# A change to a kernel

A Trainium2 kernel in raw Bass. Each change is traced through the code before it is run; then its result is given, and at the end why.

## The inputs

From the reference program:

~~~python
D_MODEL = 1024
BATCH = 1
SEQ = 512
DEPTH = 2
GRID_W = 64
CTX_LEN = 256
N_MIXERS = 2
N_FNET_LAYERS = (DEPTH + 1) // 2
N_RWKV_LAYERS = DEPTH // 2
N_VRES_LAYERS = N_RWKV_LAYERS - 1
FNET_GROUPS = 4
FNET_GROUP_DIM = D_MODEL // FNET_GROUPS
HEAD_SIZE = 64
N_HEADS = D_MODEL // HEAD_SIZE
D_DECAY_LORA = 64
D_AAA_LORA = 64
D_MV_LORA = 32
D_GATE_LORA = 128
N_DIRS = 2
N_EXPERTS = 16
D_EXPERT = 1024
CAPACITY_FACTOR = 2
NORM_EPS = 1e-6
LNX_EPS = 64e-5
CHUNK = 128
D_MIX = D_MODEL
GMLP_HEADS = 4
GMLP_HEAD_DIM = 64
GMLP_W = GMLP_HEADS * GMLP_HEAD_DIM
SSD_HEADS = 6
SSD_HEAD_DIM = 64
SSD_W = SSD_HEADS * SSD_HEAD_DIM
SSD_GROUPS = 2
SSD_STATE = 64
SSD_CONV = 4
SSD_XBC = SSD_W + 2 * SSD_GROUPS * SSD_STATE
MLA_HEADS = 6
MLA_NOPE = 64
MLA_ROPE = 32
MLA_V = 64
MLA_W = MLA_HEADS * MLA_V
MLA_Q_RANK = 384
MLA_KV_RANK = 256
ROPE_BASE = 10000.0
D_FF = 4 * D_MODEL
EPS = 1e-6
IN_WIDTHS = (2 * GMLP_W, SSD_W, SSD_XBC, SSD_HEADS, MLA_Q_RANK, MLA_KV_RANK, MLA_ROPE)
def setup_inputs(seed=0):
    out = dict(first_inputs(seed))
    for name, value in second_inputs(seed + 1).items():
        if name != "x":
            out[name + "_2"] = value
    return out
def setup_inputs(seed=0):
    import zlib
    import numpy as np
    out = dict(_drawn_inputs(seed))
    spreads = {}
    factors = {'ada_b': 3.055,
     'fnet_bo': 8.0,
     'rw_w1': 3.51,
     'rw_w2': 3.481,
     'rw_lnx_b': 8.0,
     'gmlp_v_norm_g_2': 8.0,
     'gmlp_b_s_2': 8.0,
     'ssd_conv_b_2': 2.832,
     'ssd_norm_g_2': 4.084,
     'mla_q_norm_g_2': 8.0,
     'mla_kv_norm_g_2': 8.0,
     'final_norm_g_2': 2.816}
    for name, (base, spread) in spreads.items():
        noise = np.random.default_rng([zlib.crc32(name.encode()), seed]).standard_normal(out[name].shape)
        drawn = base * np.exp(spread * noise) if base else spread * noise
        out[name] = __import__('jax').numpy.asarray(drawn.astype(out[name].dtype))
    for name, factor in factors.items():
        out[name] = (out[name] * factor).astype(out[name].dtype)
    return out
~~~

## The kernel

This version passes the check below. Parts that the changes do not touch are left out, as marked.

~~~python
import math
from contextlib import ExitStack
import numpy as np
import concourse.bass as bass
from concourse import mybir
F32 = mybir.dt.float32
F32R = mybir.dt.float32r
ALU = mybir.AluOpType
ACT = mybir.ActivationFunctionType
AX = mybir.AxisListType.X
P = 128
D = 1024
KT = D // P
TX, TC = 512, 256
TA = TX + TC
SEGS = ((0, TX), (TX, TC))
XSEG = ((0, TX),)
NE = 16
CAPX, CAPC = 2 * TX // NE, 2 * TC // NE
# ... lines 20 to 22 left out
NCHX, NCHC = TX // CH, TC // CH
NCH = NCHX + NCHC
# ... lines 25 to 30 stand in the diff
    for name, n in (
        ("norm_g", 32), ("fnet_bo", 8), ("mix", 48), ("w0", 16), ("a0", 16), ("kk", 8), ("ka", 8), ("rk", 8),
        ("lnw", 8), ("lnb", 8), ("final_g", 8), ("nmix", 16), ("nmlp", 16), ("fin2", 8), ("ada_b", 96),
        ("convw", 40), ("convb", 10), ("ssdg", 6), ("qg", 6), ("kvg", 4), ("ssdd", 6), ("c", 16), ("iop", 2), ("selc", 2),
    ):
        at[name] = off
        off += n
    return at, off
VEC, NVEC = vec_layout()
def weight_plan(a):
    plan = []
    def cols(name, src, width=256):
# ... lines 43 to 52 stand in the diff
                    plan.append((f"w{nm}{i}.{e}.{r}.{n}",
                                 a[f"moe_w{nm}"][i, e, 512 * r:512 * r + 512, 512 * n:512 * n + 512]))
        for e in range(NE):
            part("g", e)
            if e:
# ... lines 58 to 71 stand in the diff
    plan.append(("a2", a["a2cat"]))
    cols("wk", a["rw_wk"][0])
    cols("wv", a["rw_wv"][0])
    cols("wr", a["rw_wr"][0])
    plan.append(("g1", a["rw_g1"][0]))
    plan.append(("g2", a["rw_g2"][0]))
# ... lines 78 to 95 left out
        for half in range(2):
# ... lines 97 to 103 left out
def build(nc, a, out, table):
    marks = {}
    ctx = ExitStack()
    with ctx:
        def sb(name, shape):
            return ctx.enter_context(nc.sbuf_tensor(name, shape, F32))
        def semaphore(name):
            return ctx.enter_context(nc.semaphore(name))
# ... lines 112 to 116 left out
        H, H_r = both("H", [P, KT, TA])
        ring, ring_r = both("ring", [P, NSLOT, SLOT])
        vec = sb("vec", [P, NVEC])
        ident = sb("ident", [P, P])
        ones = sb("ones", [P, P])
        bones = sb("bones", [P, P])
# ... lines 123 to 132 stand in the diff
        dram = {s: nc.dram_tensor(f"st_{s}", (P, KT, TA), F32).ap() for s in STREAMS}
        def S(off, *dims, of=scr):
            n = int(np.prod(dims))
            assert off + n <= SCRW, (off, dims)
            t = of[:, off:off + n]
            if len(dims) == 2:
                return t.rearrange("p (a b) -> p a b", b=dims[1])
            if len(dims) == 3:
                return t.rearrange("p (a b c) -> p a b c", b=dims[1], c=dims[2])
            if len(dims) == 4:
                return t.rearrange("p (a b c d) -> p a b c d", b=dims[1], c=dims[2], d=dims[3])
            return t
        sems = {
            "T": semaphore("tensor_done"), "V": semaphore("vector_done"),
            "A": semaphore("scalar_done"), "G": semaphore("pool_done"),
            "const": semaphore("constants_loaded"), "out": semaphore("output_stored"),
        }
        for i in range(NSLOT):
            sems[f"slot{i}"] = semaphore(f"weight_slot_{i}_loaded")
        for i in range(5):
            sems[f"st{i}"] = semaphore(f"stage_tile_{i}_stored_by_pool")
            sems[f"sa{i}"] = semaphore(f"stage_tile_{i}_stored_by_scalar")
# ... lines 155 to 160 stand in the diff
        waited = {}
        def did(e, ins, name=None, by=1):
            count[e] += by
            if name is not None:
                assert name not in marks, name
                marks[name] = (e, count[e])
        def at(step):
            e, v = table.get(step, ("T", 1)) if not table else table[step]
            return sems[e], v
        def later(eng, step):
            e, v = table.get(step, ("T", 1)) if not table else table[step]
            fresh = waited.get((eng.engine, e), 0) < v
            if fresh:
                waited[eng.engine, e] = v
            return fresh
        def own(eng, e):
            waited[eng.engine, e] = count[e]
            return sems[e], count[e]
# ... lines 179 to 186 left out
        def bank(pe, key):
            b = nbank[0] % 8
            nbank[0] += 1
            if owner[b] is not None:
                if later(pe, "free." + owner[b]):
                    pe.wait_ge(*at("free." + owner[b]))
            owner[b] = key
            marks["bank." + key] = ("bank", b)
            return ps[:, b, :]
        def tile(eng, key):
            if later(eng, key):
                eng.wait_ge(*at(key))
            return ps[:, table["bank." + key][1] if table else 0, :]
        plan = weight_plan(a)
        place = {name: (i % NSLOT, src.shape if src is not None else None) for i, (name, src) in enumerate(plan)}
        def weight(pe, name, of=ring):
            if later(pe, "w." + name):
                pe.wait_ge(*at("w." + name))
# ... lines 205 to 210 stand in the diff
            def load(dst, src, name):
                did("const", sp.dma_start(dst, src).then_inc(inputs_in, 16), by=16)
            load(vec[:, :], a["vecs"], "c")
# ... lines 214 to 220 left out
            for i, (name, src) in enumerate(plan):
                if STOP is not None and not table.get("wf." + name) and table:
                    break
                if src is None:
                    continue
                if i >= NSLOT:
                    if later(sp, "wf." + plan[i - NSLOT][0]):
                        sp.wait_ge(*at("wf." + plan[i - NSLOT][0]))
                rows, cols = src.shape
# ... lines 230 to 235 stand in the diff
            sp.wait_ge(sems["out"], 16)
        V, A_, T_, G_ = "V", "A", "T", "G"
        def col(name, i):
            return vec[:, VEC[name] + i:VEC[name] + i + 1]
        NEXT = {"moe0": "n1", "post": "m1", "moe1": "fg", "wout0": "n30", "mlp0": "n21", "wout1": "n31", "mlp1": "end"}
        EARLY = list(NEXT.values()) if STOP is None else list(NEXT.values())[:-1]
        def residual_scalar(act, tag, segs, norm, tiles=range(KT)):
            w = sum(s[1] for s in segs)
            for m in tiles if norm in EARLY else ():
                if later(act, f"{tag}.x{m}"):
                    act.wait_ge(*at(f"{tag}.x{m}"))
                did(A_, act.activation(H[:, m, 0:w], X[:, m, 0:w], ACT.Square).then_inc(scalar_done, 1), f"{norm}.sq{m}")
        def norm_sum(dve, norm, k, w):
# ... lines 249 to 251 left out
                dve.wait_ge(*at(f"{norm}.sq0"))
            did(V, dve.tensor_tensor(H[:, 0, 0:w], H[:, 0, 0:w], H[:, k, 0:w], ALU.add).then_inc(vector_done, 1))
# ... lines 254 to 275 stand in the diff
            for s0, sn in segs:
                b = bank(pe, f"{tag}.ss{s0}")
                did(T_, pe.matmul(b[:, 0:sn], ones[:, :], H[:, 0, s0:s0 + sn], start=True, stop=True).then_inc(tensor_done, 1), f"{tag}.ss{s0}")
        def norm_vector(dve, tag, segs, gain, shift):
            w = sum(s[1] for s in segs)
            rs = small_rs
            for k in range(1, KT) if tag not in EARLY else ():
                norm_sum(dve, tag, k, w)
            for step in [f"free.{tag}.ss{s0}" for s0, _ in segs]:
# ... lines 285 to 290 stand in the diff
                    did(V, dve.scalar_tensor_tensor(H[:, k, s0:s0 + sn], X[:, k, s0:s0 + sn], gain(i, k),
# ... lines 292 to 350 stand in the diff
                    b = bank(pe, f"{tag}.{m}.{s0}")
                    for k in range(kt):
                        if later(pe, ready(k)):
                            pe.wait_ge(*at(ready(k)))
                        ins = pe.matmul(b[:, 0:sn], w[:, k, (m % 2) * P:(m % 2) * P + P], rhs(k, s0, sn),
                                        start=k == 0, stop=k == kt - 1)
# ... lines 357 to 364 stand in the diff
                    x = X[:, m, s0:s0 + sn]
# ... lines 366 to 372 stand in the diff
                    norm_sum(dve, norm, m - 1, w)
            if norm in EARLY and KT - 1 in tiles:
                norm_sum(dve, norm, KT - 1, w)
# ... lines 376 to 412 stand in the diff
                    t = tile(dve, f"f1.{tt}.{g}")
                    did(V, dve.tensor_copy(Z[:, tt, g, :], t).then_inc(vector_done, 1), f"free.f1.{tt}.{g}")
            for s0, sn in (SEGS[1], SEGS[0]):
                for d in range(KT):
# ... lines 417 to 429 stand in the diff
        HDC = S(18432, 256)
# ... lines 431 to 451 left out
        def experts_tensor(pe, i, gather, spread):
# ... lines 453 to 475 left out
            def turn(e):
                if later(pe, f"hd{i}.{e}"):
                    pe.wait_ge(*at(f"hd{i}.{e}"))
                b = bank(pe, f"hx{i}.{e}")
                for f in range(4):
                    ins = pe.transpose(b[:, f * P:f * P + P], HDX[:, f * P:f * P + P], ident[:, :])
                did(T_, ins.then_inc(tensor_done, 1), f"hx{i}.{e}")
                if i == 0:
                    b = bank(pe, f"hc{i}.{e}")
                    for f in range(2):
                        ins = pe.transpose(b[:, f * P:f * P + P], HDC[:, f * P:f * P + P], ident[:, :])
                    did(T_, ins.then_inc(tensor_done, 1), f"hc{i}.{e}")
# ... lines 488 to 492 left out
            for e in range(NE):
                xs = XS((e // 4) % 2)
                def first(nm):
# ... lines 496 to 569 left out
        def moe_tensor(pe, i):
            segs = moe_segs(i)
# ... lines 572 to 582 left out
            for tt in range(ntt):
                for half in range(2):
                    b = bank(pe, f"ht{i}.{tt}.{half}")
                    for k in range(4):
                        ins = pe.transpose(b[:, k * P:k * P + P], H[:, 4 * half + k, tt * P:tt * P + P], ident[:, :])
                    did(T_, ins.then_inc(tensor_done, 1), f"ht{i}.{tt}.{half}")
            if later(pe, f"aff{i}"):
                pe.wait_ge(*at(f"aff{i}"))
            for n, (s0, sn) in enumerate(segs):
                b = bank(pe, f"at{i}.{s0}")
# ... lines 593 to 598 stand in the diff
            for tt in range(ntt):
# ... lines 600 to 629 left out
            for m in range(KT):
                for s0, sn in segs:
# ... lines 632 to 637 left out
                    did(T_, ins.then_inc(tensor_done, 1), f"mo{i}.{m}.{s0}")
        def moe_scalar(act, i):
# ... lines 640 to 643 left out
            for tt in range(ntt):
                for half in range(2):
                    t = tile(act, f"ht{i}.{tt}.{half}")
                    did(A_, act.activation(HT[:, tt, 512 * half:512 * half + 512], t, ACT.Copy).then_inc(scalar_done, 1), f"free.ht{i}.{tt}.{half}")
# ... lines 648 to 653 stand in the diff
                    t = tile(act, f"ab{i}.{pre}{j}")
# ... lines 655 to 657 left out
                    did(A_, act.activation(AB[:, n % 2, 0:w], t[:, 0:w], ACT.Copy).then_inc(scalar_done, 1), f"free.ab{i}.{pre}{j}")
            experts_scalar(act, i, spread)
            residual_scalar(act, f"mo{i}", moe_segs(i), NEXT[f"moe{i}"])
        def moe_vector(dve, i):
            segs = moe_segs(i)
# ... lines 663 to 672 left out
            did(V, dve.tensor_reduce(MX[:, 0:ntt], AFF[:, 0:ntt, :], AX, ALU.add).then_inc(vector_done, 1))
# ... lines 674 to 676 left out
            did(V, dve.tensor_tensor(AFF[:, 0:ntt, :], AFF[:, 0:ntt, :],
                                     MX[:, 0:ntt].unsqueeze(2).to_broadcast([P, ntt, NE]), ALU.mult).then_inc(vector_done, 1), f"aff{i}")
# ... lines 679 to 690 left out
            for s0, sn in segs:
                did(V, dve.tensor_tensor_scan(RANK[:, s0:s0 + sn], ones[0:NE, 0:1].to_broadcast([NE, sn]),
                                              WORK[:, s0:s0 + sn], 0.0, ALU.mult, ALU.add).then_inc(vector_done, 1))
# ... lines 694 to 696 left out
            did(V, dve.tensor_scalar(POSM[:, 0:w], RANK[:, 0:w], -1.0, None, ALU.add).then_inc(vector_done, 1), f"posm{i}")
# ... lines 698 to 700 left out
            def onehot(q):
# ... lines 702 to 704 left out
                for tt in range(ntt):
                    c = CAPX if tt < 4 else CAPC
                    did(V, dve.tensor_tensor(
                        GM[:, tt, 0:4 * c].rearrange("p (e c) -> p e c", c=c),
                        iota[:, 0:c].unsqueeze(1).to_broadcast([P, 4, c]),
                        POST[:, tt, 4 * q:4 * q + 4].unsqueeze(2).to_broadcast([P, 4, c]), ALU.is_equal).then_inc(vector_done, 1))
# ... lines 711 to 726 left out
            def spread(part):
                for n, pre, j in spread_items(i, part):
                    sn, sm = (TX, SMX) if pre == "" else (TC, SMC)
                    t = tile(dve, f"pb{i}.{pre}{j}")
                    if later(dve, f"free.ab{i}.{pre}{j}"):
                        dve.wait_ge(*at(f"free.ab{i}.{pre}{j}"))
# ... lines 733 to 739 stand in the diff
            for r in (0, 32):
                did("aux", pool.dma_start(sel[r:r + NE, :, :], a["sel"].rearrange("e (j p) -> e j p", p=P)).then_inc(constants_in, 16), f"sel{i}" if r else None, by=16)
# ... lines 742 to 1013 left out
        EP, EN, EM, CS = (take_scr(512) for _ in range(4))
# ... lines 1015 to 1121 left out
        def wkv_vector(dve):
# ... lines 1123 to 1131 left out
            def scan(u, d, c, img, first):
# ... lines 1133 to 1135 left out
                cs, lw = (CS, ld[:, 4, :]) if d == 0 else (CS[:, ::-1], ld[:, 4, ::-1])
# ... lines 1137 to 1323 left out
        def post_pool(pool):
            for m in range(KT):
# ... lines 1326 to 1330 left out
                if later(pool, f"free.bo.{m}"):
                    pool.wait_ge(*at(f"free.bo.{m}"))
                did(G_, pool.tensor_tensor(YC, YC, BV, ALU.add).then_inc(pool_done, 1))
                pool.wait_ge(*own(pool, G_))
                did(G_, pool.tensor_tensor(YA[:, m, :], YC, PL[m % 4][:, 4, :], ALU.mult).then_inc(pool_done, 1), f"yo.{m}")
        def post_vector(dve):
            def centre(m):
# ... lines 1338 to 1342 left out
                did(V, dve.scalar_tensor_tensor(YC, t, -1.0 / 64, YA[:, m, :], ALU.mult, ALU.add).then_inc(vector_done, 1), f"free.mu.{m}")
                t = tile(dve, f"bo.{m}")
                did(V, dve.tensor_tensor(BV, t, PL[m % 4][:, 3, :], ALU.mult).then_inc(vector_done, 1), f"free.bo.{m}")
            def bonus(m):
                if later(dve, f"pl.{m}"):
                    dve.wait_ge(*at(f"pl.{m}"))
                if m >= 2:
                    if later(dve, f"bo.{m - 2}"):
                        dve.wait_ge(*at(f"bo.{m - 2}"))
                pl = PL[m % 4]
                did(V, dve.tensor_tensor(pl[:, 1, :], pl[:, 1, :], pl[:, 2, :], ALU.add).then_inc(vector_done, 1))
# ... lines 1354 to 1359 left out
            for m in range(KT):
# ... lines 1361 to 1366 left out
                    dve.wait_ge(*at(f"free.va.{m}"))
# ... lines 1368 to 1374 stand in the diff
                    did(f"sa{m % 4}", act.dma_start(PL[m % 4][:, n, :], dram[s][:, m, 0:TX]).then_inc(sems[f"sa{m % 4}"], 16), by=16)
# ... lines 1376 to 1383 left out
            def root(m):
# ... lines 1385 to 1388 left out
                did(A_, act.activation(PW[m % 2][3], t, ACT.Sqrt, bias=eps[:, 1:2], scale=1.0 / 64).then_inc(scalar_done, 1), f"free.va.{m}")
# ... lines 1390 to 1393 left out
            for m in range(KT):
# ... lines 1395 to 1399 left out
                did(A_, act.activation(YC, YC, ACT.Identity, bias=col("lnb", m), scale=col("lnw", m)).then_inc(scalar_done, 1), f"yn.{m}")
# ... lines 1401 to 1407 left out
        def post_tensor(pe):
            def one(key, src, after=None):
                b = bank(pe, key)
                if after:
                    if later(pe, after):
                        pe.wait_ge(*at(after))
# ... lines 1414 to 1421 left out
            linear_tensor(pe, "wo", "wo", lambda k, s0, sn: YA[:, k, s0:s0 + sn], XSEG, lambda k: f"yo.{k}")
# ... lines 1423 to 1442 left out
        def mla_tensor(pe, l):
# ... lines 1444 to 1520 left out
            def turn(n):
                h, i = ORDER[n]
                if later(pe, f"{t0}pn{n}"):
                    pe.wait_ge(*at(f"{t0}pn{n}"))
                b = bank(pe, f"{t0}pt{n}")
                for j in range(i + 1):
                    ins = pe.transpose(b[:, j * P:j * P + P], PB[:, n % 2, j * P:j * P + P], ident[:, :])
                did(T_, ins.then_inc(tensor_done, 1), f"{t0}pt{n}")
# ... lines 1529 to 2059 left out
        def mlp_scalar(act, l):
# ... lines 2061 to 2074 left out
            for j, (half, kind, i, n, name) in enumerate(slots):
                if kind == 1:
# ... lines 2077 to 2082 left out
                    for f in (16 * half + 2 * i, 16 * half + 2 * i + 1):
                        if later(act, f"{t0}rl{f}"):
                            act.wait_ge(*at(f"{t0}rl{f}"))
                        if half and f == 16:
                            if later(act, f"wf.{slots[15][4]}"):
                                act.wait_ge(*at(f"wf.{slots[15][4]}"))
                        did(A_, act.activation(HBH[:, f % 16, :], RL[:, f % 2, :], ACT.Copy).then_inc(scalar_done, 1), f"{t0}hbh{f}")
# ... lines 2090 to 2093 left out
        def mlp_vector(dve, l):
            t0 = f"i{l}."
            slots = mlp_slots(l)
            def low_weights(j):
# ... lines 2098 to 2101 left out
                did(V, dve.tensor_tensor(ring_r[:, at_slot, :], ring[:, at_slot, :], WHI[j % 2].bitcast(F32), ALU.subtract).then_inc(vector_done, 1), f"ws.{name}")
            low_weights(0)
            for k in range(KT):
                if later(dve, f"{t0}hh{k}"):
                    dve.wait_ge(*at(f"{t0}hh{k}"))
                did(V, dve.tensor_tensor(H_r[:, k, 0:TX], H[:, k, 0:TX], HHI[:, k, :].bitcast(F32), ALU.subtract).then_inc(vector_done, 1), f"{t0}hl{k}")
            low_weights(1)
            for j, (half, kind, i, n, name) in enumerate(slots):
                if kind == 1:
                    for f in (16 * half + 2 * i, 16 * half + 2 * i + 1):
                        if later(dve, f"free.{t0}m1.{f}"):
                            dve.wait_ge(*at(f"free.{t0}m1.{f}"))
# ... lines 2114 to 2119 left out
                elif i == 3:
                    residual_vector(dve, f"{t0}m2{half}", XSEG, None, NEXT[f"mlp{l}"] if half else None,
                                    range(4 * n, 4 * n + 4))
# ... lines 2123 to 2129 stand in the diff
            return names + ["end"]
# ... lines 2131 to 2145 stand in the diff
                elif st == "fnet":
                    fnet_tensor(pe)
                elif st[:3] == "moe":
                    moe_tensor(pe, int(st[3]))
                elif st == "rw":
# ... lines 2151 to 2161 left out
                elif st[:4] == "wout":
                    l = int(st[4])
                    linear_tensor(pe, f"wo{l}", f"i{l}.wout", lambda k, s0, sn: MIX[:, k, s0:s0 + sn], XSEG,
# ... lines 2165 to 2171 stand in the diff
            did(V, dve.memset(csil[:, :, :], 0.0).then_inc(vector_done, 1))
# ... lines 2173 to 2175 left out
            did(V, dve.memset(eps[:, 2:3], 1e-12).then_inc(vector_done, 1), "eps")
            if later(dve, "const"):
# ... lines 2178 to 2189 stand in the diff
                    for k in range(KT):
                        did(V, dve.tensor_copy(X[:, k, 0:TX], H[:, k, 0:TX]).then_inc(vector_done, 1))
                elif st[:2] == "n2":
                    norm_vector(dve, st, XSEG, vgain("nmix", int(st[2])), False)
                elif st[:2] == "n3":
                    norm_vector(dve, st, XSEG, vgain("nmlp", int(st[2])), False)
                elif st == "end":
                    if STOP is None:
                        norm_vector(dve, st, XSEG, vgain("fin2", 0), False)
                    else:
                        if later(dve, "end.sq7"):
                            dve.wait_ge(*at("end.sq7"))
                        did(V, dve.tensor_copy(small[:, 0:1], small[:, 1:2]).then_inc(vector_done, 1), "end.sum")
                        if later(dve, "end.ss0"):
                            dve.wait_ge(*at("end.ss0"))
                        did(V, dve.tensor_copy(H[:, :, 0:TX], X[:, :, 0:TX]).then_inc(vector_done, 1))
# ... lines 2206 to 2221 left out
                    ssd_vector(dve, int(st[3]))
                elif st[:4] == "wout":
# ... lines 2224 to 2230 stand in the diff
        def _(act):
            if later(act, "const"):
                act.wait_ge(*at("const"))
            if later(act, "eps"):
                act.wait_ge(*at("eps"))
# ... lines 2236 to 2247 stand in the diff
                    moe_scalar(act, int(st[3]))
                elif st == "rw":
                    rw_scalar(act)
                elif st == "wkv":
# ... lines 2252 to 2259 left out
                    ssd_scalar(act, int(st[3]))
                elif st[:4] == "wout":
# ... lines 2262 to 2268 stand in the diff
        def _(pool):
            for st in stages():
                if st[:3] == "moe":
                    moe_pool(pool, int(st[3]))
                elif st == "rw":
# ... lines 2274 to 2276 left out
                elif st == "post":
                    post_pool(pool)
                elif st[:3] == "mla":
                    mla_pool(pool, int(st[3]))
                elif st[:4] == "gmlp":
# ... lines 2282 to 2288 stand in the diff
    return marks
def feature_cols(v):
# ... lines 2291 to 2293 left out
def constants():
    f = np.float32
    c = {}
    def dft(n):
        ang = 2 * np.pi * (np.outer(np.arange(n), np.arange(n)) % n) / n
        return np.cos(ang) / np.sqrt(n), np.sin(ang) / np.sqrt(n)
    cs, sn = dft(256)
    c["dftC"] = np.concatenate([cs, sn], 1)
    c["dftTc"] = np.concatenate([cs, -sn], 1)
    cs, sn = dft(TX)
# ... lines 2304 to 2315 left out
    for d in range(2):
        strict, incl = (s < t, s <= t) if d == 0 else (s > t, s >= t)
        md.append(np.tile(np.concatenate([strict, incl], 1), (2, 1)))
        for l in range(LEVELS):
            lo, hi = (s >> l, t >> l) if d == 0 else (t >> l, s >> l)
            lm.append(np.tile((lo % 2 == 0) & (hi == lo + 1), (2, 1)))
# ... lines 2322 to 2385 left out
~~~

## The check

Each version is built for the chip and then run in the instruction-level simulator with its race detector on. The run must end, and the outputs must be finite and agree with the reference within bounds. A version can fail by a data race, a semaphore race, a deadlock, NaN or inf, wrong values, a read of memory that it has not written, or a refusal by the build. The simulator fills memory that was never written with NaN and refuses most reads of bytes that still belong to an earlier tile.

## Change 1, to the kernel above

~~~diff
--- before.py
+++ after.py
@@ -25,6 +25,8 @@
 LEVELS = 6
 STREAMS = ("kk", "kka0", "kka1", "kd0", "kd1", "lw0", "lw1", "v", "r", "g")
 VEC_PARTS = {}
+ADA_BLOCKS = 24
+ADA_HEAD, ADA_F1, ADA_F2, ADA_FO, ADA_M0, ADA_TOPK = (0, 8), (8, 16), (16, 24), (24, 28), (28, 38), (38, 48)
 STOP = None
 def vec_layout():
     off, at = 0, {}
@@ -43,10 +45,14 @@
         n = src.shape[1]
         for i, c in enumerate(range(0, n, width)):
             plan.append((f"{name}.{i}", src[:, c:min(n, c + width)]))
-    def ada(i):
-        cols(f"ada{i}", a["ada_w"][i])
+    def ada(first, last):
+        for b in range(first, last):
+            i, c = b // ADA_BLOCKS, 256 * (b % ADA_BLOCKS)
+            plan.append((f"ada.{b}", a["ada_w"][i][:, c:c + 256]))
     def moe(i):
         plan.append((f"router{i}", a["moe_router"][i]))
+        if i == 0:
+            ada(*ADA_TOPK)
         def part(nm, e):
             for r in range(2):
                 for n in range(2):
@@ -58,14 +64,12 @@
                 part("d", e - 1)
             part("u", e)
         part("d", NE - 1)
-    ada(0)
-    plan.append(("dftC", a["dftC"]))
-    plan.append(("dftTc", a["dftTc"]))
-    plan.append(("dftT.0", a["dftT"][:, 0:TX]))
-    plan.append(("dftT.1", a["dftT"][:, TX:2 * TX]))
-    cols("fwo", a["fnet_wo"][0])
+    ada(0, ADA_F2[1])
+    for n in range(4):
+        plan.append((f"fwo.{n}", a["fnet_wo"][0][:, 256 * n:256 * n + 256]))
+        ada(ADA_FO[0] + n, ADA_FO[0] + n + 1)
+    ada(*ADA_M0)
     moe(0)
-    ada(1)
     plan.append(("w1", a["w1cat"]))
     plan.append(("w2", a["w2cat"]))
     plan.append(("a1", a["a1cat"]))
@@ -123,10 +127,10 @@
         id64 = sb("id64", [P, 64])
         iota = sb("iota", [P, 64])
         eps = sb("eps", [P, 4])
-        ada = sb("ada", [P, 48, 2])
-        gsc = sb("gsc", [P, 2, KT, 2])
+        ada = sb("ada", [P, 2, 48, 2])
         csil = sb("csil", [P, KT, 32])
         small = sb("small", [P, 256])
+        gsc = small[:, 80:144].rearrange("p (l n k c) -> p l n k c", l=2, n=2, c=2)
         SCRW = 22900
         scr, scr_r = both("scr", [P, SCRW])
         ps = ctx.enter_context(nc.psum_tensor("ps", [P, 8, 512], F32))
@@ -155,6 +159,7 @@
         for i in range(2):
             sems[f"ld{i}"] = semaphore(f"chunk_buffer_{i}_loaded")
         sems["aux"] = semaphore("stage_constants_loaded")
+        sems["dft"] = semaphore("dft_tables_loaded")
         tensor_done, vector_done, scalar_done, pool_done = (sems[e] for e in "TVAG")
         inputs_in, constants_in, output_out = sems["const"], sems["aux"], sems["out"]
         count = dict.fromkeys(sems, 0)
@@ -205,6 +210,9 @@
             s, (rows, cols) = place[name]
             n = max(1, rows // P)
             return of[0:min(P, rows), s, 0:n * cols].rearrange("p (k c) -> p k c", c=cols)
+        DFT_C = S(12288, 2, 512)
+        DFT_TC = S(13312, 2, 512)
+        DFT_T = S(14336, 4, 2 * TX)
         block = ctx.enter_context(nc.Block())
         @block.sync
         def _(sp):
@@ -230,6 +238,10 @@
                 n = max(1, rows // P)
                 dst = ring[0:min(P, rows), i % NSLOT, 0:n * cols].rearrange("p (k c) -> p k c", c=cols)
                 did(f"slot{i % NSLOT}", sp.dma_start(dst, src.rearrange("(k p) c -> p k c", p=min(P, rows))).then_inc(sems[f"slot{i % NSLOT}"], 16), "w." + name, by=16)
+                if name == f"ada.{ADA_HEAD[1] - 1}":
+                    for t, nm in ((DFT_C, "dftC"), (DFT_TC, "dftTc"), (DFT_T, "dftT")):
+                        did("dft", sp.dma_start(t, a[nm].rearrange("(k p) c -> p k c", p=P)).then_inc(sems["dft"], 16), by=16)
+                    marks["dft"] = ("dft", count["dft"])
             if later(sp, "final"):
                 sp.wait_ge(*at("final"))
             did("out", sp.dma_start(out.rearrange("(k p) t -> p k t", p=P), H[:, :, 0:TX]).then_inc(output_out, 16), by=16)
@@ -254,22 +266,31 @@
             dve.wait_ge(*own(dve, V))
             if k == KT - 1:
                 marks[f"{norm}.sum"] = (V, count[V])
-        def norm_scalar(act, tag, segs, n, shift):
+        def squares_scalar(act, tag, segs):
             w = sum(s[1] for s in segs)
-            rs = small_rs
             for k in range(KT) if tag not in EARLY else ():
                 did(A_, act.activation(H[:, k, 0:w], X[:, k, 0:w], ACT.Square).then_inc(scalar_done, 1), f"{tag}.sq{k}")
+        def root_scalar(act, tag, segs):
+            rs = small_rs
             for s0, sn in segs:
                 t = tile(act, f"{tag}.ss{s0}")
                 did(A_, act.activation(rs[:, s0:s0 + sn], t[:, 0:sn], ACT.Sqrt, bias=eps[:, 0:1], scale=1.0 / D).then_inc(scalar_done, 1), f"free.{tag}.ss{s0}")
+        def shift_scalar(act, tag, segs):
+            layer, n = ADA_OF[tag]
+            if later(act, f"adb.{ADA_BLOCKS * layer + 12 * n + 3}"):
+                act.wait_ge(*at(f"adb.{ADA_BLOCKS * layer + 12 * n + 3}"))
+            for k in range(KT):
+                if later(act, f"{tag}.g{k}"):
+                    act.wait_ge(*at(f"{tag}.g{k}"))
+                for i, (s0, sn) in enumerate(segs):
+                    did(A_, act.activation(H[:, k, s0:s0 + sn], H[:, k, s0:s0 + sn], ACT.Identity,
+                                           bias=ada[:, layer, 24 * n + k, i:i + 1]).then_inc(scalar_done, 1))
+                marks[f"{tag}.h{k}"] = (A_, count[A_])
+        def norm_scalar(act, tag, segs, shift):
+            squares_scalar(act, tag, segs)
+            root_scalar(act, tag, segs)
             if shift:
-                for k in range(KT):
-                    if later(act, f"{tag}.g{k}"):
-                        act.wait_ge(*at(f"{tag}.g{k}"))
-                    for i, (s0, sn) in enumerate(segs):
-                        did(A_, act.activation(H[:, k, s0:s0 + sn], H[:, k, s0:s0 + sn], ACT.Identity,
-                                               bias=ada[:, shift[0] + k, i:i + 1]).then_inc(scalar_done, 1))
-                    marks[f"{tag}.h{k}"] = (A_, count[A_])
+                shift_scalar(act, tag, segs)
         def norm_tensor(pe, tag, segs):
             if later(pe, f"{tag}.sum"):
                 pe.wait_ge(*at(f"{tag}.sum"))
@@ -285,6 +306,8 @@
                 if later(dve, step):
                     dve.wait_ge(*at(step))
             did(V, dve.reciprocal(rs[:, 0:w], rs[:, 0:w]).then_inc(vector_done, 1))
+            if tag in ADA_OF:
+                gain_vector(dve, *ADA_OF[tag])
             dve.wait_ge(*own(dve, V))
             for k in range(KT):
                 for i, (s0, sn) in enumerate(segs):
@@ -292,59 +315,63 @@
                                                     rs[:, s0:s0 + sn], ALU.mult, ALU.mult).then_inc(vector_done, 1))
                 marks[f"{tag}.{'g' if shift else 'h'}{k}"] = (V, count[V])
         small_rs = S(SCRW - TA, TA)
-        AP_ = S(0, 2, 256)
-        def ada_tensor(pe, i):
-            def turn(blk):
-                n = blk // 6
-                if blk % 6 == 0:
-                    ada_bank[0] = bank(pe, f"ada{i}.{n}")
-                if later(pe, f"free.ad{i}.{blk}"):
-                    pe.wait_ge(*at(f"free.ad{i}.{blk}"))
-                for j in range(2):
-                    m = 2 * (blk % 6) + j
-                    ins = pe.matmul(ada_bank[0][:, 2 * m:2 * m + 2], AP_[:, blk % 2, j * P:j * P + P],
-                                    vec[:, VEC["selc"]:VEC["selc"] + 2], start=True, stop=True)
-                did(T_, ins.then_inc(tensor_done, 1), f"ada{i}.{n}" if blk % 6 == 5 else f"adt{i}.{blk}")
-                if blk % 6 == 5:
-                    marks[f"adt{i}.{blk}"] = (T_, count[T_])
-            ada_bank = [None]
-            if later(pe, "csil"):
-                pe.wait_ge(*at("csil"))
-            for blk in range(24):
-                w = weight(pe, f"ada{i}.{blk}")
-                b = bank(pe, f"ad{i}.{blk}")
-                for half in range(2):
-                    for c in range(4):
-                        ins = pe.matmul(b[32 * c:32 * c + 32, 0:256], csil[:, 2 * c + half, :], w[:, 2 * c + half, :],
-                                        start=half == 0, stop=half == 1)
-                did(T_, ins.then_inc(tensor_done, 1), f"ad{i}.{blk}")
-                marks[f"wf.ada{i}.{blk}"] = (T_, count[T_])
-                if blk:
-                    turn(blk - 1)
-            turn(23)
-        def ada_vector(dve, i):
-            for blk in range(24):
-                if blk >= 2:
-                    if later(dve, f"adt{i}.{blk - 2}"):
-                        dve.wait_ge(*at(f"adt{i}.{blk - 2}"))
-                t = tile(dve, f"ad{i}.{blk}")
-                did(V, dve.tensor_copy(AP_[:, blk % 2, :], t[:, 0:256]).then_inc(vector_done, 1), f"free.ad{i}.{blk}")
-                if blk % 6 == 0 and blk:
-                    part(dve, i, blk // 6 - 1)
-            part(dve, i, 3)
-            dve.wait_ge(*own(dve, V))
-            for n in range(2):
-                sc = ada[:, 24 * n + 8:24 * n + 16, :]
-                g = vec[:, VEC["norm_g"] + 16 * i + 8 * n:VEC["norm_g"] + 16 * i + 8 * n + 8]
-                did(V, dve.scalar_tensor_tensor(gsc[:, n, :, :], sc, 1.0,
-                                                g.unsqueeze(2).to_broadcast([P, KT, 2]), ALU.add, ALU.mult).then_inc(vector_done, 1), f"gsc{i}.{n}")
-            dve.wait_ge(*own(dve, V))
-        def part(dve, i, n):
-            t = tile(dve, f"ada{i}.{n}")
-            o = VEC["ada_b"] + 48 * i + 12 * n
-            did(V, dve.tensor_tensor(ada[:, 12 * n:12 * n + 12, :], t[:, 0:24].rearrange("p (m c) -> p m c", c=2),
-                                     vec[:, o:o + 12].unsqueeze(2).to_broadcast([P, 12, 2]), ALU.add).then_inc(vector_done, 1), f"free.ada{i}.{n}")
-        def linear_tensor(pe, tag, wname, rhs, segs, ready, mtiles=8, kt=KT, after=None):
+        AP_ = S(18432, 2, 256)
+        ADA_OF = {"n0": (0, 0), "m0": (0, 1), "n1": (1, 0), "m1": (1, 1)}
+        ada_bank = {}
+        def ada_block(pe, b):
+            w = weight(pe, f"ada.{b}")
+            ada_bank[b] = bank(pe, f"ad.{b}")
+            for half in range(2):
+                for c in range(4):
+                    ins = pe.matmul(ada_bank[b][32 * c:32 * c + 32, 0:256], csil[:, 2 * c + half, :], w[:, 2 * c + half, :],
+                                    start=half == 0, stop=half == 1)
+            did(T_, ins.then_inc(tensor_done, 1), f"ad.{b}")
+            marks[f"wf.ada.{b}"] = (T_, count[T_])
+        def ada_turn(pe, b):
+            if later(pe, f"adc.{b}"):
+                pe.wait_ge(*at(f"adc.{b}"))
+            for j in range(2):
+                ins = pe.matmul(ada_bank[b][:, 256 + 2 * j:258 + 2 * j], AP_[:, b % 2, j * P:j * P + P],
+                                vec[:, VEC["selc"]:VEC["selc"] + 2], start=True, stop=True)
+            did(T_, ins.then_inc(tensor_done, 1), f"adt.{b}")
+        def ada_tensor(pe, b, last=False):
+            ada_block(pe, b)
+            if b and b != ADA_F1[0]:
+                ada_turn(pe, b - 1)
+            if last:
+                ada_turn(pe, b)
+        def ada_copy(act, b):
+            if b >= 2:
+                if later(act, f"adt.{b - 2}"):
+                    act.wait_ge(*at(f"adt.{b - 2}"))
+            t = tile(act, f"ad.{b}")
+            did(A_, act.activation(AP_[:, b % 2, :], t[:, 0:256], ACT.Copy).then_inc(scalar_done, 1), f"adc.{b}")
+        def ada_bias(act, b):
+            t = tile(act, f"ad.{b}")
+            if later(act, f"adt.{b}"):
+                act.wait_ge(*at(f"adt.{b}"))
+            layer, m = b // ADA_BLOCKS, 2 * (b % ADA_BLOCKS)
+            for j in range(2):
+                did(A_, act.activation(ada[:, layer, m + j, :], t[:, 256 + 2 * j:258 + 2 * j], ACT.Identity,
+                                       bias=col("ada_b", 48 * layer + m + j)).then_inc(scalar_done, 1))
+            marks[f"adb.{b}"] = marks[f"free.ad.{b}"] = (A_, count[A_])
+        def ada_scalar(act, b, last=False):
+            ada_copy(act, b)
+            if b and b != ADA_F1[0]:
+                ada_bias(act, b - 1)
+            if last:
+                ada_bias(act, b)
+        def gain_vector(dve, layer, n):
+            if later(dve, f"adb.{ADA_BLOCKS * layer + 12 * n + 7}"):
+                dve.wait_ge(*at(f"adb.{ADA_BLOCKS * layer + 12 * n + 7}"))
+            sc = ada[:, layer, 24 * n + 8:24 * n + 16, :]
+            g = vec[:, VEC["norm_g"] + 16 * layer + 8 * n:VEC["norm_g"] + 16 * layer + 8 * n + 8]
+            did(V, dve.scalar_tensor_tensor(gsc[:, layer, n, :, :], sc, 1.0,
+                                            g.unsqueeze(2).to_broadcast([P, KT, 2]), ALU.add, ALU.mult).then_inc(vector_done, 1))
+        def gate_vector(dve, layer, n):
+            if later(dve, f"adb.{ADA_BLOCKS * layer + 12 * n + 11}"):
+                dve.wait_ge(*at(f"adb.{ADA_BLOCKS * layer + 12 * n + 11}"))
+        def linear_tensor(pe, tag, wname, rhs, segs, ready, mtiles=8, kt=KT, between=None):
             for m in range(mtiles):
                 w = weight(pe, f"{wname}.{m // 2}")
                 for s0, sn in segs:
@@ -357,8 +384,12 @@
                     did(T_, ins.then_inc(tensor_done, 1), f"{tag}.{m}.{s0}")
                 if m % 2 == 1 or m == mtiles - 1:
                     marks[f"wf.{wname}.{m // 2}"] = (T_, count[T_])
+                    if between:
+                        between(m // 2)
         def residual_vector(dve, tag, segs, gate=None, norm=None, tiles=range(KT)):
             w = sum(s[1] for s in segs)
+            if gate is not None:
+                gate_vector(dve, *gate)
             for m in tiles:
                 for i, (s0, sn) in enumerate(segs):
                     t = tile(dve, f"{tag}.{m}.{s0}")
@@ -366,7 +397,7 @@
                     if gate is None:
                         ins = dve.tensor_tensor(x, t[:, 0:sn], x, ALU.add)
                     else:
-                        ins = dve.scalar_tensor_tensor(x, t[:, 0:sn], ada[:, gate + m, i:i + 1], x, ALU.mult, ALU.add)
+                        ins = dve.scalar_tensor_tensor(x, t[:, 0:sn], ada[:, gate[0], 24 * gate[1] + 16 + m, i:i + 1], x, ALU.mult, ALU.add)
                     did(V, ins.then_inc(vector_done, 1), f"free.{tag}.{m}.{s0}")
                 marks[f"{tag}.x{m}"] = (V, count[V])
                 if norm in EARLY and m >= 2:
@@ -376,37 +407,44 @@
         Z = S(0, 6, 4, 512)
         fb = small[:, 0:16].rearrange("p (k c) -> p k c", c=2)
         def fnet_tensor(pe):
-            w = weight(pe, "dftC")
+            if later(pe, "dft"):
+                pe.wait_ge(*at("dft"))
             for tt in range(6):
                 for g in range(4):
                     b = bank(pe, f"f1.{tt}.{g}")
                     for k in range(2):
                         if later(pe, f"n0.h{2 * g + k}"):
                             pe.wait_ge(*at(f"n0.h{2 * g + k}"))
-                        ins = pe.matmul(b, H[:, 2 * g + k, tt * P:tt * P + P], w[:, k, :], start=k == 0, stop=k == 1)
+                        ins = pe.matmul(b, H[:, 2 * g + k, tt * P:tt * P + P], DFT_C[:, k, :], start=k == 0, stop=k == 1)
                     did(T_, ins.then_inc(tensor_done, 1), f"f1.{tt}.{g}")
-            marks["wf.dftC"] = (T_, count[T_])
-            for s0, sn, tts, ws in ((TX, TC, (4, 5), ("dftTc",)), (0, TX, (0, 1, 2, 3), ("dftT.0", "dftT.1"))):
+                    if (4 * tt + g) % 3 == 2:
+                        ada_tensor(pe, ADA_F1[0] + (4 * tt + g) // 3)
+            for s0, sn, tts in ((TX, TC, (4, 5)), (0, TX, (0, 1, 2, 3))):
                 for d in range(KT):
                     b = bank(pe, f"f2.{d}.{s0}")
                     for cs in range(2):
-                        w = weight(pe, ws[cs % len(ws)])
                         for n, tt in enumerate(tts):
                             if later(pe, f"free.f1.{tt}.{d // 2}"):
                                 pe.wait_ge(*at(f"free.f1.{tt}.{d // 2}"))
-                            rhs = w[:, n, cs * TC:cs * TC + TC] if len(ws) == 1 else w[:, n, :]
+                            rhs = DFT_T[:, n, cs * TX:cs * TX + TX] if s0 == 0 else DFT_TC[:, n, cs * TC:cs * TC + TC]
                             o = cs * 256 + (d % 2) * P
                             ins = pe.matmul(b[:, 0:sn], Z[:, tt, d // 2, o:o + P], rhs,
                                             start=cs == 0 and n == 0, stop=cs == 1 and n == len(tts) - 1)
                     did(T_, ins.then_inc(tensor_done, 1), f"f2.{d}.{s0}")
-                for wn in ws:
-                    marks["wf." + wn] = (T_, count[T_])
-            linear_tensor(pe, "fo", "fwo", lambda k, s0, sn: H[:, k, s0:s0 + sn], SEGS, lambda k: f"free.f2.{k}.0")
+                    if d % 2:
+                        ada_tensor(pe, ADA_F2[0] + (0 if s0 else 4) + d // 2)
+            linear_tensor(pe, "fo", "fwo", lambda k, s0, sn: H[:, k, s0:s0 + sn], SEGS, lambda k: f"free.f2.{k}.0",
+                          between=lambda n: ada_tensor(pe, ADA_FO[0] + n))
         def fnet_scalar(act):
             for tt in range(6):
-                for g in range(1, 4, 2):
-                    t = tile(act, f"f1.{tt}.{g}")
-                    did(A_, act.activation(Z[:, tt, g, :], t, ACT.Copy).then_inc(scalar_done, 1), f"free.f1.{tt}.{g}")
+                for g in range(4):
+                    if g % 2:
+                        t = tile(act, f"f1.{tt}.{g}")
+                        did(A_, act.activation(Z[:, tt, g, :], t, ACT.Copy).then_inc(scalar_done, 1), f"free.f1.{tt}.{g}")
+                    if (4 * tt + g) % 3 == 2:
+                        ada_scalar(act, ADA_F1[0] + (4 * tt + g) // 3)
+            for b in range(ADA_F2[0], ADA_FO[1]):
+                ada_scalar(act, b)
         def fnet_vector(dve):
             for tt in range(6):
                 for g in range(0, 4, 2):
@@ -417,13 +455,14 @@
                     t = tile(dve, f"f2.{d}.{s0}")
                     did(V, dve.tensor_copy(H[:, d, s0:s0 + sn], t[:, 0:sn]).then_inc(vector_done, 1), f"free.f2.{d}.{s0}")
             bo = vec[:, VEC["fnet_bo"]:VEC["fnet_bo"] + 8].unsqueeze(2).to_broadcast([P, KT, 2])
-            did(V, dve.tensor_tensor(fb, ada[:, 16:24, :], bo, ALU.mult).then_inc(vector_done, 1))
+            gate_vector(dve, 0, 0)
+            did(V, dve.tensor_tensor(fb, ada[:, 0, 16:24, :], bo, ALU.mult).then_inc(vector_done, 1))
             dve.wait_ge(*own(dve, V))
             for k in range(KT):
                 for i, (s0, sn) in enumerate(SEGS):
                     did(V, dve.tensor_scalar(X[:, k, s0:s0 + sn], X[:, k, s0:s0 + sn], fb[:, k, i:i + 1], None, ALU.add).then_inc(vector_done, 1))
             dve.wait_ge(*own(dve, V))
-            residual_vector(dve, "fo", SEGS, 16)
+            residual_vector(dve, "fo", SEGS, (0, 0))
         HT = S(0, 6, D)
         YSX = S(6144, 8, D)
         YSC = S(14336, 4, D)
@@ -593,6 +632,9 @@
                 for tt in range(sn // P):
                     ins = pe.transpose(b[0:NE, tt * P:tt * P + P], AFF[:, s0 // P + tt, :], ident[:, :])
                 did(T_, ins.then_inc(tensor_done, 1), f"at{i}.{s0}")
+            if i == 0:
+                for b in range(*ADA_TOPK):
+                    ada_tensor(pe, b, b == ADA_TOPK[1] - 1)
             if later(pe, f"posm{i}"):
                 pe.wait_ge(*at(f"posm{i}"))
             b = bank(pe, f"pt{i}")
@@ -648,6 +690,9 @@
             for s0, sn in moe_segs(i):
                 t = tile(act, f"at{i}.{s0}")
                 did(A_, act.activation(AT[:, s0:s0 + sn], t[0:NE, 0:sn], ACT.Copy).then_inc(scalar_done, 1), f"free.at{i}.{s0}")
+            if i == 0:
+                for b in range(*ADA_TOPK):
+                    ada_scalar(act, b, b == ADA_TOPK[1] - 1)
             def spread(part):
                 for n, pre, j in spread_items(i, part):
                     w = TX if pre == "" else TC
@@ -733,7 +778,7 @@
                     did(V, dve.scalar_tensor_tensor(sm[:, j, :], t[:, 0:sn], col("iop", 0 if pre == "" else 1),
                                                     AB[:, n % 2, 0:sn], ALU.is_equal, ALU.mult).then_inc(vector_done, 1), f"free.pb{i}.{pre}{j}")
             experts_vector(dve, i, onehot, take, spread)
-            residual_vector(dve, f"mo{i}", segs, 40, NEXT[f"moe{i}"])
+            residual_vector(dve, f"mo{i}", segs, (i, 1), NEXT[f"moe{i}"])
         def moe_pool(pool, i):
             if later(pool, f"xs{i}.3.{KT - 1}"):
                 pool.wait_ge(*at(f"xs{i}.3.{KT - 1}"))
@@ -1368,7 +1413,7 @@
                 did(V, dve.reciprocal(SD, SD).then_inc(vector_done, 1))
                 dve.wait_ge(*own(dve, V))
                 did(V, dve.tensor_tensor(YC, YC, SD, ALU.mult).then_inc(vector_done, 1), f"yd.{m}")
-            residual_vector(dve, "wo", XSEG, 16, NEXT["post"])
+            residual_vector(dve, "wo", XSEG, (1, 0), NEXT["post"])
         def post_scalar(act):
             def loads(m):
                 for n, s in enumerate(("r", "kd0", "kd1", "v", "g")):
@@ -2123,7 +2168,7 @@
                 if j + 2 < len(slots):
                     low_weights(j + 2)
         def stages():
-            names = ["ada0", "n0", "fnet", "m0", "moe0", "ada1", "n1", "rw", "wkv", "post", "m1", "moe1", "fg"]
+            names = ["ada0", "n0", "fnet", "m0", "moe0", "n1", "rw", "wkv", "post", "m1", "moe1", "fg"]
             for l in range(2):
                 names += [f"n2{l}", f"mla{l}", f"gmlp{l}", f"ssd{l}", f"wout{l}", f"n3{l}", f"mlp{l}"]
             names = names[:names.index(STOP) + 1] if STOP else names
@@ -2131,15 +2176,27 @@
         def vgain(name, i):
             return lambda s, k: col(name, 8 * i + k)
         def again(n):
-            return lambda s, k: gsc[:, n, k, s:s + 1]
+            return lambda s, k: gsc[:, n[0], n[1], k, s:s + 1]
         @block.tensor
         def _(pe):
             if later(pe, "const"):
                 pe.wait_ge(*at("const"))
             for st in stages():
-                if st in ("ada0", "ada1"):
-                    ada_tensor(pe, int(st[3]))
-                elif st in ("n0", "m0", "n1"):
+                if st == "ada0":
+                    for b in range(*ADA_HEAD):
+                        ada_tensor(pe, b, b == ADA_HEAD[1] - 1)
+                        if b == 3:
+                            norm_tensor(pe, "n0", SEGS)
+                elif st == "n0":
+                    pass
+                elif st == "m0":
+                    half = (ADA_M0[0] + ADA_M0[1]) // 2
+                    for b in range(ADA_M0[0], half):
+                        ada_tensor(pe, b)
+                    norm_tensor(pe, st, SEGS)
+                    for b in range(half, ADA_M0[1]):
+                        ada_tensor(pe, b)
+                elif st == "n1":
                     norm_tensor(pe, st, SEGS)
                 elif st == "m1" or st == "fg" or st[:2] in ("n2", "n3") or st == "end":
                     norm_tensor(pe, st, XSEG)
@@ -2165,7 +2222,7 @@
                                   lambda k: f"i{l}.mix")
                 elif st[:3] == "mlp":
                     mlp_tensor(pe, int(st[3]))
-                if st not in ("ada0", "ada1", "end"):
+                if st not in ("ada0", "end"):
                     phase(pe, T_, st)
         @block.vector
         def _(dve):
@@ -2178,12 +2235,10 @@
                 dve.wait_ge(*at("const"))
             did(V, dve.tensor_scalar(small[:, 32:40], vec[:, VEC["ka"]:VEC["ka"] + 8], -1.0, 1.0, ALU.mult, ALU.add).then_inc(vector_done, 1))
             for st in stages():
-                if st in ("ada0", "ada1"):
-                    ada_vector(dve, int(st[3]))
-                elif st in ("n0", "m0", "n1"):
-                    norm_vector(dve, st, SEGS, again(0 if st[0] == "n" else 1), True)
+                if st in ("n0", "m0", "n1"):
+                    norm_vector(dve, st, SEGS, again(ADA_OF[st]), True)
                 elif st == "m1":
-                    norm_vector(dve, st, XSEG, again(1), True)
+                    norm_vector(dve, st, XSEG, again(ADA_OF[st]), True)
                 elif st == "fg":
                     norm_vector(dve, st, XSEG, vgain("final_g", 0), False)
                     dve.wait_ge(*own(dve, V))
@@ -2224,7 +2279,7 @@
                     residual_vector(dve, f"wo{st[4]}", XSEG, None, NEXT[st])
                 elif st[:3] == "mlp":
                     mlp_vector(dve, int(st[3]))
-                if st not in ("ada0", "ada1", "end"):
+                if st not in ("ada0", "end"):
                     phase(dve, V, st)
                     dve.wait_ge(*own(dve, V))
         @block.scalar
@@ -2236,12 +2291,29 @@
             did(A_, act.activation(csil[:, :, 0:2], vec[:, VEC["c"]:VEC["c"] + 16].rearrange("p (k c) -> p k c", c=2),
                                    ACT.Silu).then_inc(scalar_done, 1), "csil")
             for st in stages():
-                if st in ("n0", "m0", "n1"):
-                    norm_scalar(act, st, SEGS, KT, (0,) if st[0] == "n" else (24,))
+                if st == "ada0":
+                    squares_scalar(act, "n0", SEGS)
+                    for b in range(*ADA_HEAD):
+                        ada_scalar(act, b, b == ADA_HEAD[1] - 1)
+                        if b == 3:
+                            root_scalar(act, "n0", SEGS)
+                elif st == "n0":
+                    shift_scalar(act, "n0", SEGS)
+                elif st == "m0":
+                    half = (ADA_M0[0] + ADA_M0[1]) // 2
+                    squares_scalar(act, st, SEGS)
+                    for b in range(ADA_M0[0], half):
+                        ada_scalar(act, b)
+                    root_scalar(act, st, SEGS)
+                    for b in range(half, ADA_M0[1]):
+                        ada_scalar(act, b)
+                    shift_scalar(act, st, SEGS)
+                elif st == "n1":
+                    norm_scalar(act, st, SEGS, True)
                 elif st == "m1":
-                    norm_scalar(act, st, XSEG, KT, (24,))
+                    norm_scalar(act, st, XSEG, True)
                 elif st == "fg" or st[:2] in ("n2", "n3") or st == "end":
-                    norm_scalar(act, st, XSEG, KT, None)
+                    norm_scalar(act, st, XSEG, False)
                 elif st == "fnet":
                     fnet_scalar(act)
                 elif st[:3] == "moe":
@@ -2262,7 +2334,7 @@
                     residual_scalar(act, f"wo{st[4]}", XSEG, NEXT[st])
                 elif st[:3] == "mlp":
                     mlp_scalar(act, int(st[3]))
-                if st not in ("ada0", "ada1", "end"):
+                if st not in ("ada0", "end"):
                     phase(act, A_, st)
                     act.wait_ge(*own(act, A_))
         @block.gpsimd
@@ -2282,7 +2354,7 @@
                     gmlp_pool(pool, int(st[4]))
                 elif st[:3] == "ssd":
                     ssd_pool(pool, int(st[3]))
-                if st not in ("ada0", "ada1", "end"):
+                if st not in ("ada0", "end"):
                     phase(pool, G_, st)
                     if count[G_]:
                         pool.wait_ge(*own(pool, G_))
~~~

### Trace

1. Hunks in order, no judgement.
 - Constants: block ranges HEAD 0-7, F1 8-15, F2 16-23, FO 24-27, M0 28-37, TOPK 38-47.
 - `weight_plan`: 48 `ada.b` entries are spread through layer 0; the dft entries leave the ring.
 - Buffers: `ada` becomes [P,2,48,2], `gsc` becomes `small[:,80:144]`, and there is a new semaphore `dft`.
 - Tables `DFT_C`, `DFT_TC`, `DFT_T` go in scratch, loaded by the sync queue after `ada.7`.
 - `norm_scalar` is split into squares, root and shift. `gain_vector` moves inside `norm_vector`.
 - The ada functions now work per block: one bank `ad.b` holds product columns 0:256 and turned columns 256:260. `AP_` moves to 18432.
 - `linear_tensor` gains `between`. `residual_vector` takes a (layer, n) gate.
 - fnet, moe and the stage loops call `ada_tensor`/`ada_scalar`. Stage `ada1` goes.

2. Scratch ranges. `Z` is 0-12288, `DFT_C` 12288-13312, `DFT_TC` 13312-14336, `DFT_T` 14336-18432, `AP_` 18432-18944, `small_rs` 22132-22900. These are disjoint. `AP_` overlaps `HDC` (18432-18688), which the experts use after the TOPK blocks. What moe keeps at 18688-18944 is in left-out lines. `ada` grows by 96 floats and `gsc` gives back 32, so the growth is 256 bytes per partition.

3. Do the dft loads arrive before use? Three DMAs add 16 each, the mark is 48, and PE waits for `dft` before the first `f1`. The full total is required, so an intermediate count cannot release it. Closed by `if later(pe, "dft"): pe.wait_ge(*at("dft"))`.

4. Do the gain, shift and gate waits cover their columns? Block b writes columns 2(b%24) and the next. Shift reads 24n..24n+7, blocks 12n..12n+3, and waits for `adb` +3. Gain reads blocks 12n+4..12n+7 and waits for +7. Gate reads 12n+8..12n+11 and waits for +11. For layer 1, n=1 the last is 24+12+11=47, the last block of TOPK. All match. The `gsc` view has 2*2*8*2=64 columns, equal to 80:144. After `gain_vector` comes `dve.wait_ge(*own(dve, V))`, before the first read of `gsc`.

5. One block in detail. PE writes `ad.b` columns 0:256. ACT waits for `ad.b` through `tile`, then copies to `AP_[b%2]` and marks `adc.b`. PE waits for `adc.b`, then writes columns 256:260 with start=True and marks `adt.b`. ACT waits for `adt.b` and reads them. The start=True clears the bank's written bits, as the Trainium skill's PSUM page says, but not its data, and the 0:256 accumulation is complete. ACT and PE never touch this bank unordered. Reuse of `AP_[b%2]` waits for `adt.{b-2}`. This part is sound.

6. The head. ACT does the n0 squares, then blocks 0-3 and the root. PE does blocks 0-3 and then `norm_tensor`, which waits for `n0.sum`; DVE needs only the squares for that. DVE then needs `free.n0.ss*` and `adb.7`. Block 7 has last=True, so `ada_turn(pe, 7)` and `ada_bias(act, 7)` are issued in the head. No cycle. Block 8 skips the turn of 7 through `b != ADA_F1[0]`.

7. Elsewhere turn(b-1) is issued only in `ada_tensor(pe, b)`, after `ada_block(pe, b)` has taken its bank. The bank of b-1 is freed by `marks[f"free.ad.{b}"]`, set in `ada_bias`, which waits for `adt.{b-1}`. Question: can the 8-bank rotation come round to the bank of b-1 before turn(b-1)? That is safe only while fewer than 8 banks are taken in between.
 - F1: three `f1` banks plus the next ada bank, 4.
 - F1 to F2 (15 to 16): the last F1 call is at 4*5+3=23, b=15; two `f2` banks plus one, 3.
 - FO: 2 m tiles times 2 segments plus one, 5.
 - FO to M0 (27 to 28): block 28 is the first thing in m0, 1.
 - M0 middle: half=33; after block 32 come two `m0.ss` banks, then block 33, 3.
 All are under 8.

8. M0 to TOPK (37 to 38). The m0 stage ends with `for b in range(half, ADA_M0[1]): ada_tensor(pe, b)`, with no last. Its final call issues block 37 and turn 36, so turn 37 waits for `ada_tensor(pe, 38)`. In `moe_tensor` that call stands after the `at` transposes. Before it, `for tt in range(ntt): for half in range(2): b = bank(pe, f"ht{i}.{tt}.{half}")` runs. With 768 tokens ntt is 6 (`HT = S(0, 6, D)`), so that is 12 banks, then 2 for `at0`, besides any for the router. At least 14 banks are taken.

9. Concrete rotation: let `ad.37` own bank q. Seven further `bank` calls take q+1..q+7 and the eighth returns to q, no later than the eighth `ht` bank. There `owner[q]` is `ad.37`, so PE executes `pe.wait_ge(*at("free.ad.37"))`. Could an earlier wait have covered it, so that `later` drops it? The value is the A count after `ada_bias(act, 37)`, later than anything PE has waited for, so the wait is emitted.

10. Who raises A that far? `ada_bias(act, 37)` is called only from `ada_scalar(act, 38)`, since the blocks in ACT's m0 stage end with copy 37 and bias 36. `ada_scalar(act, 38)` is in `moe_scalar` after the `ht` and `at` copies. Those need `ht` and `at` tiles that PE has not issued, and bias 37 itself needs `adt.37`, behind the blocked wait on PE. PE waits for ACT and ACT waits for PE. Could left-out moe or phase lines flush turn 37? They are unchanged lines, and `ada_turn` and `adt.{b}` exist only in the added code. The cycle does not depend on timing.

11. Remaining places. Within TOPK each block takes one bank, and block 47 has last=True. Plan order matches PE's order: `router0`, then 38-47, then the experts; and `fwo.n` then `ada.{24+n}`. No weight-slot cycle appears there.

12. Weighing: the data paths, gate columns and PSUM handshakes hold. The possible overlap at 18688-18944 lies in unseen lines and would matter only from block 38, which is never reached. The certain fault is the turn of block 37 held over 14 or more bank allocations. The forecast is that PE stops in moe0 on `free.ad.37`, and the run deadlocks.

Verdict before the run: it deadlocks (chance of passing: 3 in 100).

### Result

The version failed with a data race.

~~~text
RaceCondition: Single-core race (core 0)
READ(csil) without proper synchronization with prior op WRITE(csil) which is DVE instruction #1, but this READ is only synchronized with DVE instructions through #0.
Prior Instruction I-19737 : DVE Memset out=[dt.float32@csil_set:[[256, 128], [1, 256]]] mode=Const constant=0  update:S[vector_done]++1
Current Instruction I-983 :  PE Matmult wait:S[weight_slot_0_loaded]>=16 out=[dt.float32@ps_set:[[4096, 32], [1, 256]]] in=[dt.float32@ring_set:[[16384, 128], [1, 256]], dt.float32@csil_set:[[256, 128], [1, 32]]] start_tensor_calc=True stop_tensor_calc=False tile_size=(128, 32) tile_position=(0, 0) 
~~~

## Trying a fix

The message sets PE's read of `csil` in I-983 against the DVE memset I-19737, DVE instruction #1; PE is synchronized with DVE only through #0. I-983 itself waits only for `weight_slot_0_loaded` at 16. It is the first matmul of `ada_block(pe, 0)`. ACT waits for `eps`, marked after that memset, then writes columns 0:2 with `Silu` and marks `csil`. The old `ada_tensor` waited for `csil`; change 1 dropped that wait, and the trace missed it. A repair must order PE after both writes. A wait on `csil` in `ada_block`, the one reader printed, does so, since ACT has waited for the memset. Trace steps 8 to 10 found a second fault, which the race came before: turn and bias 37 are deferred across the `ht` banks. Both are moved to the end of m0, and block 38 must not repeat them.

~~~diff
--- before.py
+++ after.py
@@ -320,4 +320,6 @@
         ada_bank = {}
         def ada_block(pe, b):
+            if later(pe, "csil"):
+                pe.wait_ge(*at("csil"))
             w = weight(pe, f"ada.{b}")
             ada_bank[b] = bank(pe, f"ad.{b}")
@@ -337,5 +339,5 @@
         def ada_tensor(pe, b, last=False):
             ada_block(pe, b)
-            if b and b != ADA_F1[0]:
+            if b and b not in (ADA_F1[0], ADA_TOPK[0]):
                 ada_turn(pe, b - 1)
             if last:
@@ -358,5 +360,5 @@
         def ada_scalar(act, b, last=False):
             ada_copy(act, b)
-            if b and b != ADA_F1[0]:
+            if b and b not in (ADA_F1[0], ADA_TOPK[0]):
                 ada_bias(act, b - 1)
             if last:
@@ -2196,5 +2198,5 @@
                     norm_tensor(pe, st, SEGS)
                     for b in range(half, ADA_M0[1]):
-                        ada_tensor(pe, b)
+                        ada_tensor(pe, b, b == ADA_M0[1] - 1)
                 elif st == "n1":
                     norm_tensor(pe, st, SEGS)
@@ -2307,5 +2309,5 @@
                     root_scalar(act, st, SEGS)
                     for b in range(half, ADA_M0[1]):
-                        ada_scalar(act, b)
+                        ada_scalar(act, b, b == ADA_M0[1] - 1)
                     shift_scalar(act, st, SEGS)
                 elif st == "n1":
~~~

The wait on `csil` comes before every modulation matmul, and the `Silu` it names follows the memset, so the race closes; ACT needs nothing from PE before it. Turn 37 and bias 37 now run once each inside m0, so the bank of `ad.37` is free before the `ht` rotation. `AP_` reuse by block 38 still waits for `adt.36`. The main remaining risk is the scratch at 18688-18944, and `small[:, 80:144]`, whose other users may be in left-out lines. Chance of passing: 77 in 100.

The patched version passed the check.

The run confirms that the patched version passes; it was not run on a chip. The wait on `csil` cures the race and adds no order beyond what the operand needs. The hunks for block 37 were not tested alone, and no run showed the deadlock that they remove.

## Why change 1 failed

The removed `ada_tensor(pe, i)` had `if later(pe, "csil"): pe.wait_ge(*at("csil"))` just before its loop over the blocks. That wait protected these matmuls in the passing kernel, for both writers of `csil`.

The rule comes from the Trainium skill's architecture overview: engines run in parallel and are ordered only by semaphores. The waits on `const` and on the weight slot are raised by DMAs and say nothing of DVE or ACT. A chip could therefore multiply by unfilled or half-written `csil`. Whether the weight DMA usually hides this is not run.

The trace in hindsight. Step 5 went wrong. It followed `ad.b`, `AP_` and the turn, then closed with "This part is sound" without asking who writes the stationary operand of the block's first matmuls. Step 6 walked the head and asked only about cycles, and step 12 repeated that "the data paths" hold. No step listed the waits removed with the old function. The deleted line `pe.wait_ge(*at("csil"))` has no added counterpart in the diff, which showed the fault before the run.

The block 37 deadlock of steps 8 to 10 follows from the printed lines, but no run reached it, because the race is met first, at block 0. In the patched version block 37 gets `last` on both engines in m0, and `ADA_TOPK[0]` skips the late turn and bias. Step 12 foresaw a deadlock as the result because the earlier race was left out.

To carry over. When a function that issued matmuls is replaced by per-block helpers, list every wait the old body held and find, for each operand still used, that wait or another that gives the same order in the new code, starting with the waits for operands loaded or computed once before its loop, such as `csil`.
